# A change to a kernel

A Trainium2 kernel in Tile for eight cores. Each change is traced through the code before it is run; then its result is given, and at the end why.

## The inputs

From the reference program:

~~~python
D_MODEL = 1024
BATCH = 1
SEQ = 256
DEPTH = 2
RMS_EPS = 1e-6
MASK_VALUE = -1e30
LB_FLOOR = 1e-20
ATT_DK = 64
ATT_HEADS = D_MODEL // (2 * ATT_DK)
ATT_DV = 2 * ATT_DK
ATT_QK_WIDTH = ATT_HEADS * 2 * ATT_DK
ATT_V_WIDTH = ATT_HEADS * ATT_DV
ATT_BLOCK = 128
POOL_WINDOWS = (2, 4, 8, 16)
POOL_GROUPS = 4
POOL_WIDTH = D_MODEL
POOL_GW = POOL_WIDTH // POOL_GROUPS
HGRN_DK = 128
HGRN_DV = 128
HGRN_HEADS = D_MODEL // HGRN_DV
HGRN_K_WIDTH = HGRN_HEADS * HGRN_DK
HGRN_V_WIDTH = HGRN_HEADS * HGRN_DV
HGRN_CHUNK = 64
N_BRANCHES = 3
IN_SIZES = (ATT_QK_WIDTH, ATT_QK_WIDTH, ATT_V_WIDTH, POOL_WIDTH,
            HGRN_K_WIDTH, HGRN_K_WIDTH, HGRN_V_WIDTH, HGRN_V_WIDTH, N_BRANCHES * D_MODEL)
IN_COLS = sum(IN_SIZES)
PEER_HEADS = 8
PEER_DQ = 256
PEER_DHALF = PEER_DQ // 2
PEER_NKEYS = 128
PEER_NEXPERTS = PEER_NKEYS * PEER_NKEYS
PEER_TOPK = 16
PEER_TOKEN_BLOCK = 128
kernel_name = "hybrid_diffattn_pool_hgrn2_peer_adaln"
_drawn_inputs = setup_float32
def setup_float32(seed: int = 0) -> dict:
    key = jax.random.key(0)
    ks = jax.random.split(key, 19)
    D = D_MODEL
    def nrm(k, shape, scale):
        return jax.random.normal(k, shape, jnp.float32) * scale
    return {
        "x": nrm(ks[0], (BATCH, SEQ, D), 1.0),
        "c": nrm(ks[1], (BATCH, D), 1.0),
        "ada_w": nrm(ks[2], (DEPTH, D, 6 * D), 0.5 * D ** -0.5),
        "ada_b": nrm(ks[3], (DEPTH, 6 * D), 0.02),
        "norm_mix_g": 1.0 + nrm(ks[4], (DEPTH, D), 0.05),
        "w_in": nrm(ks[5], (DEPTH, D, IN_COLS), D ** -0.5),
        "diff_lambda": nrm(ks[6], (DEPTH, 4, ATT_DK), 0.1),
        "diff_subln_g": 1.0 + nrm(ks[7], (DEPTH, ATT_DV), 0.05),
        "pool_w": nrm(ks[8], (DEPTH, POOL_GROUPS, POOL_GW, POOL_GW), POOL_GW ** -0.5),
        "pool_scale": 1.0 + nrm(ks[9], (DEPTH, POOL_WIDTH), 0.05),
        "hgrn_lower_bounds": 1.0 + nrm(ks[10], (DEPTH, HGRN_K_WIDTH), 0.1),
        "hgrn_norm_g": 1.0 + nrm(ks[11], (DEPTH, HGRN_DV), 0.05),
        "w_out": nrm(ks[12], (DEPTH, D, D), D ** -0.5),
        "norm_ffn_g": 1.0 + nrm(ks[13], (DEPTH, D), 0.05),
        "peer_w_query": nrm(ks[14], (DEPTH, D, PEER_HEADS * PEER_DQ), D ** -0.5),
        "peer_sub_keys": nrm(ks[15], (DEPTH, 2, PEER_NKEYS, PEER_DHALF), PEER_DHALF ** -0.5),
        "peer_u": nrm(ks[16], (DEPTH, PEER_NEXPERTS, D), D ** -0.5),
        "peer_v": nrm(ks[17], (DEPTH, PEER_NEXPERTS, D), 1.0),
        "final_g": 1.0 + nrm(ks[18], (D,), 0.05),
    }
def setup_float32(seed=0):
    import zlib
    import numpy as np
    out = dict(_drawn_inputs(seed))
    spreads = {}
    factors = {'hgrn_lower_bounds': 26.098}
    for name, (base, spread) in spreads.items():
        noise = np.random.default_rng([zlib.crc32(name.encode()), seed]).standard_normal(out[name].shape)
        drawn = base * np.exp(spread * noise) if base else spread * noise
        out[name] = __import__('jax').numpy.asarray(drawn.astype(out[name].dtype))
    for name, factor in factors.items():
        out[name] = (out[name] * factor).astype(out[name].dtype)
    return out
def setup_inputs():
    return {k: jnp.asarray(v).astype(jnp.bfloat16) for k, v in setup_float32(0).items()}
~~~

## The kernel

This version passes the check below. Parts that the changes do not touch are left out, as marked.

~~~python
import math
import numpy as np
import ml_dtypes
import concourse.bass as bass
from concourse import mybir
ALL = ("core_a", "core_b", "hbm")
RG = [list(range(8))]
F32 = mybir.dt.float32
BF = mybir.dt.bfloat16
U32 = mybir.dt.uint32
AF = mybir.ActivationFunctionType
OP = mybir.AluOpType
AX = mybir.AxisListType
NLAYER = 2
EPS = 1e-6
LN_SHIFT = 32
LN_OFF = LN_SHIFT * math.log(2.0)
def input_shard_spec():
    return {
        "ada_w": (None, None, ALL),
        "ada_b": (None, ALL),
        "pool_w": (None, ("core_a", "core_b"), None, "hbm"),
        "pool_scale": (None, ALL),
        "hgrn_lower_bounds": (None, ALL),
        "w_out": (None, None, ALL),
        "peer_w_query": (None, None, ALL),
        "peer_u": (None, ALL, None),
        "peer_v": (None, ALL, None),
    }
# ... lines 30 to 56 left out
def kernel(tc, ins, outs):
    nc = tc.nc
    V, S, G, T, D = nc.vector, nc.scalar, nc.gpsimd, nc.tensor, nc.sync
# ... lines 60 to 68 left out
    t_iota = nc.inline_tensor(np.tile(np.arange(128, dtype=np.float32), (128, 1)).astype(bfn), name="t_iota")
    t_iota16 = nc.inline_tensor(np.tile(np.arange(16, dtype=np.float32), (128, 1)), name="t_iota16")
    from contextlib import ExitStack
    with ExitStack() as es:
        cst = es.enter_context(tc.tile_pool(name="cst", bufs=1))
        wp = es.enter_context(tc.tile_pool(name="wp", bufs=1))
        w2 = es.enter_context(tc.tile_pool(name="w2", bufs=2))
        up = es.enter_context(tc.tile_pool(name="up", bufs=4))
        ap_ = es.enter_context(tc.tile_pool(name="act", bufs=1))
        sm = es.enter_context(tc.tile_pool(name="sm", bufs=1))
        pp = es.enter_context(tc.tile_pool(name="ps", bufs=5, space=bass.MemoryType.PSUM))
        ptp = es.enter_context(tc.tile_pool(name="pt", bufs=1, space=bass.MemoryType.PSUM))
        pup = es.enter_context(tc.tile_pool(name="pu", bufs=2, space=bass.MemoryType.PSUM))
        def ps(shape=(128, 512)):
            return pp.tile([128, 512], F32, name="ps", tag="ps")
        def pt():
            return ptp.tile([128, 1024], BF, name="pt", tag="pt")
        def pu():
            return pup.tile([128, 1024], BF, name="pu", tag="pu")
        def pua():
            return pup.tile([128, 512], F32, name="pua", tag="pu")
        def gather(dst, src, **kw):
            with tc.collective(replica_groups=RG, shared_outs=[dst], sems=1) as cc:
                (r,) = cc.sems
                cc.remote_dma_broadcast_einops(dst, src, remote_sem=r, **kw)
                cc.wait_inc(r, 16, acquire=[dst])
        SYNC = mybir.DependencyInfo(mybir.DependencyClass.Sync, mybir.DependencyReason.DATA)
        NOSYNC = mybir.DependencyInfo(mybir.DependencyClass.NoSync, mybir.DependencyReason.DATA)
        def after(inst, other, info=SYNC):
            tc.add_manual_dep(inst.ins, other.ins.name, info, reason="order")
        es.enter_context(tc.manual_schedule(engines={mybir.EngineType.SP}))
        R_C, R_MG, R_FG, R_FIN, R_AB, R_PS, R_LB, R_HG, R_SG = 0, 8, 24, 40, 48, 60, 62, 64, 66
        NR = 68
        eyeb = cst.tile([128, 128], BF, name="eyeb")
        rows = cst.tile([128, 128], BF, name="rows")
        V.memset(rows[:], 0.0)
        S.dma_start(out=rows[R_C:R_C + 8, :], in_=ins["c"][:, :].rearrange("o (c p) -> (o c) p", p=128))
        S.dma_start(out=eyeb[:], in_=t_eyeb[:, :])
        S.dma_start(out=rows[R_AB:R_AB + 12, :], in_=ins["ada_b"][:, :].rearrange("l (c p) -> (l c) p", p=128))
        S.dma_start(out=rows[R_MG:R_MG + 16, :], in_=ins["norm_mix_g"][:, :].rearrange("l (c p) -> (l c) p", p=128))
        xt = ap_.tile([128, 2, 1024], BF, name="xt", tag="mga")
        S.dma_start(out=xt[:], in_=ins["x"][0].rearrange("(a p) d -> p a d", p=128))
# ... lines 111 to 116 left out
        adw = wp.tile([128, NLAYER, 8, 768], BF, name="adw", tag="v")
        def load_ada(l, gate=None):
            d = D.dma_start(out=adw[:, l], in_=ins["ada_w"][l].rearrange("(c p) n -> p c n", p=128))
            if gate is not None:
                after(d, gate)
        load_ada(0)
        pid = nc.sync.partition_id()
        xo = cst.tile([128, 2, 128], BF, name="xo")
        D.dma_start(out=xo[:], in_=ins["x"][0, :, bass.ds(pid * 128, 128)].rearrange("(a p) d -> p a d", p=128))
        pm = cst.tile([128, 8], F32, name="pm")
        D.dma_start(out=pm[:], in_=t_pm[bass.ds(pid, 1)].rearrange("o p f -> (o p) f"))
        WIN = [("hf", 5120), ("hq", 4096), ("aq", 0), ("ak", 1024), ("hg", 7168),
               ("z0", 8192), ("z1", 9216), ("z2", 10240), ("av", 2048), ("pp", 3072), ("pp2", 0), ("hi", 6144)]
        def load_wz(l, wz, lo, hi, gate=None):
            for i in (0, 1, 2, 3, 8, 9, 11, 4, 5, 6, 7)[lo:hi]:
                nm, off = WIN[i]
                n = 256 if nm == "pp" else 128
                o = (pid // 2) * 256 + off if nm == "pp" else pid * 128 + off
                d = D.dma_start(out=wz[:, :, i * 128:i * 128 + n],
                                in_=ins["w_in"][l, :, bass.ds(o, n)].rearrange("(c p) n -> p c n", p=128))
                if gate is not None:
                    after(d, gate)
                    gate = None
        def load_mix_small(l, w):
            w["pw"] = w2.tile([128, 2, 128], BF, name="pw", tag="pw")
            D.dma_start(out=w["pw"][:], in_=ins["pool_w"][l, 0].rearrange("(c p) n -> p c n", p=128))
            w["wo"] = w2.tile([128, 8, 128], BF, name="wo", tag="wo")
            D.dma_start(out=w["wo"][:], in_=ins["w_out"][l].rearrange("(c p) n -> p c n", p=128))
        def load_q():
            wq = ap_.tile([128, NLAYER, 8, 256], BF, name="wq", tag="ge")
            for l in range(NLAYER):
                W[l]["wq"] = wq[:, l]
                D.dma_start(out=wq[:, l], in_=ins["peer_w_query"][l].rearrange("(c p) n -> p c n", p=128))
                W[l]["sk"] = w2.tile([128, 2, 128], BF, name="sk", tag="sk")
                D.dma_start(out=W[l]["sk"][:], in_=ins["peer_sub_keys"][l].rearrange("h k d -> k h d"))
        def load_u(l, w, gate=None):
            w["us"] = wp.tile([128, 16, 1024], BF, name=f"u{l}", tag="u")
            for e in range(0, 16, 2):
                d = D.dma_start(out=w["us"][:, e:e + 2, :], in_=ins["peer_u"][l, e * 128:(e + 2) * 128, :].rearrange("(a b) d -> b a d", b=128))
                if gate is not None:
                    after(d, gate)
                    gate = None
        def load_v(l, w, lo, hi, gate=None):
            if lo == 0:
                w["v"] = wp.tile([128, 16, 1024], BF, name=f"v{l}", tag="v")
            for e in range(2 * lo, 2 * hi, 2):
                d = D.dma_start(out=w["v"][:, e:e + 2, :], in_=ins["peer_v"][l, e * 128:(e + 2) * 128, :].rearrange("(a b) d -> b a d", b=128))
                if gate is not None:
                    after(d, gate)
                    gate = None
        W = [dict(), dict()]
        W[0]["wz"] = wp.tile([128, 8, 1536], BF, name="wz0", tag="wz")
        load_wz(0, W[0]["wz"], 0, 2)
        load_q()
        ones32 = cst.tile([128, 128], F32, name="ones32")
        V.memset(ones32[:], 1.0)
        onesm = cst.tile([128, 128], BF, name="onesm")
        V.memset(onesm[:], 1.0 / 128)
        ones1 = cst.tile([128, 1], BF, name="ones1")
        V.memset(ones1[:], 1.0)
        one32 = cst.tile([128, 1], F32, name="one32")
        V.memset(one32[:], 1.0)
        e1 = cst.tile([128, 16], F32, name="e1")
        V.memset(e1[:], math.e)
        epst = cst.tile([128, 1], F32, name="epst")
        V.memset(epst[:], EPS)
        lnoff = cst.tile([128, 256], F32, name="lnoff")
# ... lines 184 to 187 left out
        cols = cst.tile([128, NR], F32, name="cols")
        V.tensor_copy(cols[:], ptr[:, 0:NR])
        ce = cst.tile([128, 8], F32, name="ce")
# ... lines 191 to 193 left out
        cact = cst.tile([128, 8], BF, name="cact")
        V.tensor_tensor(cact[:], ce[:], cols[:, R_C:R_C + 8], OP.mult)
        adao = cst.tile([128, NLAYER, 6], F32, name="adao")
        adall = cst.tile([128, NLAYER, 48], F32, name="adall")
        ad1 = cst.tile([128, NLAYER, 2, 8], F32, name="ad1")
        own = cst.tile([128, NLAYER, 4], F32, name="own")
        def ada_mm(l, gate=None):
            pa = pua() if gate else ps()
            for i in range(6):
                for k in range(8):
                    m_ = T.matmul(pa[:, i:i + 1], lhsT=adw[:, l, k, i * 128:(i + 1) * 128], rhs=cact[:, k:k + 1], start=(k == 0), stop=(k == 7))
                    if gate is not None and i + k == 0:
                        after(m_, gate, NOSYNC)
            return V.tensor_tensor(adao[:, l, :], pa[:, 0:6], cols[:, R_AB + 6 * l:R_AB + 6 * l + 6], OP.add)
        def ada_gather(l):
            gat = cst.tile([128, 8, 6], F32, name=f"adgat{l}")
            gather(gat[:], adao[:, l, :], repeat="R p f -> S p R f")
            return gat
        def ada_post(l, gat):
            V.tensor_copy(adall[:, l, :], gat[:].rearrange("p r f -> p (r f)"))
            for n, (scb, rg) in enumerate(((8, R_MG), (32, R_FG))):
                V.scalar_tensor_tensor(ad1[:, l, n, :], adall[:, l, scb:scb + 8], 1.0, cols[:, rg + 8 * l:rg + 8 * l + 8], OP.add, OP.mult)
            tmp = cst.tile([128, 4, 8], F32, name=f"owt{l}")
            for i, src in enumerate((ad1[:, l, 0, :], ad1[:, l, 1, :], adall[:, l, 16:24], adall[:, l, 40:48])):
                V.tensor_tensor(tmp[:, i, :], src, pm[:], OP.mult)
            V.tensor_reduce(own[:, l, :], tmp[:], AX.X, OP.add)
# ... lines 220 to 222 left out
        bias_t = cst.tile([128, 384], F32, name="bias_t")
        D.dma_start(out=bias_t[:], in_=t_bias[bass.ds(pid, 1)].rearrange("o p f -> (o p) f"))
        band = cst.tile([128, 2, 256], BF, name="band")
        D.dma_start(out=band[:], in_=t_band[bass.ds(pid, 1)].rearrange("o p (a f) -> (o p) a f", a=2))
        masks = cst.tile([128, 8, 128], BF, name="masks")
        D.dma_start(out=masks[:], in_=t_masks[:, :, :])
        lamt = sm.tile([128, NLAYER, 2, 2, 64], BF, name="lamt", tag="lg", bufs=2)
        D.dma_start(out=lamt[:], in_=ins["diff_lambda"][:, :, :].rearrange("l (a b) d -> l a b d", a=2).unsqueeze(0).broadcast_to([128, NLAYER, 2, 2, 64]))
        eye32 = cst.tile([128, 128], F32, name="eye32")
        D.dma_start(out=eye32[:], in_=t_eye[:, :])
        iota = cst.tile([128, 128], BF, name="iota")
        D.dma_start(out=iota[:], in_=t_iota[:, :])
        iota16 = cst.tile([128, 16], F32, name="iota16")
        D.dma_start(out=iota16[:], in_=t_iota16[:, :])
        fin = cst.tile([128, 1], F32, name="fin")
        fint = cst.tile([128, 8], F32, name="fint")
        V.tensor_tensor(fint[:], cols[:, R_FIN:R_FIN + 8], pm[:], OP.mult)
        V.tensor_reduce(fin[:], fint[:], AX.X, OP.add)
        lamp = sm.tile([128, NLAYER, 2, 64], F32, name="lamp", tag="lg", bufs=2)
        V.tensor_tensor(lamp[:], lamt[:, :, :, 0, :], lamt[:, :, :, 1, :], OP.mult)
        lams = cst.tile([128, NLAYER, 2], F32, name="lams")
        V.tensor_reduce(lams[:], lamp[:], AX.X, OP.add)
        S.activation(lams[:], lams[:], AF.Exp)
        nlam = cst.tile([128, NLAYER], F32, name="nlam")
        sgain = cst.tile([128, NLAYER], F32, name="sgain")
# ... lines 248 to 251 left out
        lbv = cst.tile([128, NLAYER], F32, name="lbv")
        lbm = cst.tile([128, NLAYER], F32, name="lbm")
        lb1 = cst.tile([128, NLAYER], F32, name="lb1")
        lmx = cst.tile([128, 1], F32, name="lmx")
        V.tensor_reduce(lmx[:], cols[:, R_LB:R_LB + 2], AX.X, OP.max, negate=True)
        lbe = cst.tile([128, 2], F32, name="lbe")
        lbs = cst.tile([128, 1], F32, name="lbs")
# ... lines 259 to 264 left out
        xj = sm.tile([128, 256], F32, name="xj", tag="xj", bufs=2)
# ... lines 266 to 269 left out
        st = {}
        def norm_first():
            hT = ap_.tile([128, 8, 256], BF, name="hT", tag="hT")
            for a in range(2):
                ss = sm.tile([128, 1], F32, name="ss", tag="ss")
                sq = ap_.tile([128, 1024], BF, name="sqx", tag="gr")
                S.activation(sq[:], xt[:, a, :], AF.Square, accum_out=ss[:])
                S.activation(ss[:], ss[:], AF.Ln, scale=1.0 / 1024, bias=epst[:, 0:1])
                S.activation(ss[:], ss[:], AF.Exp, scale=-0.5)
                xn = ap_.tile([128, 1024], BF, name="xn", tag="gs")
                V.tensor_scalar(xn[:], xt[:, a, :], ss[:, 0:1], None, OP.mult)
                p = pu()
                for c in range(8):
                    T.transpose(p[:, c * 128:(c + 1) * 128], xn[:, c * 128:(c + 1) * 128], eyeb[:])
                for c in range(8):
                    if (c + a) % 2:
                        st["h0"] = S.activation(hT[:, c, a * 128:(a + 1) * 128], p[:, c * 128:(c + 1) * 128], AF.Identity,
                                     scale=ad1[:, 0, 0, c:c + 1], bias=adall[:, 0, c:c + 1])
                    else:
                        V.tensor_scalar(hT[:, c, a * 128:(a + 1) * 128], p[:, c * 128:(c + 1) * 128],
                                        ad1[:, 0, 0, c:c + 1], adall[:, 0, c:c + 1], OP.mult, OP.add)
            return hT
        def ssq_cols(sq, dst):
            p = ps()
            for a in range(2):
                T.matmul(p[:, a:a + 1], lhsT=sq[:, a * 128:(a + 1) * 128], rhs=ones1[:], start=True, stop=True)
            V.tensor_copy(dst[:, 0:2], p[:, 0:2])
            V.tensor_tensor(dst[:, 2:4], p[:, 0:2], dst[:, 0:2], OP.subtract)
        def rstd_tok(q4, gelu=False):
            rt = sm.tile([128, 2], F32, name="rt", tag="rt")
            V.tensor_reduce(rt[:], q4.rearrange("p r (h a) -> p a r h", h=2), AX.XY, OP.add)
            ln = S.activation(rt[:], rt[:], AF.Ln, scale=1.0 / 1024, bias=epst[:, 0:1])
            if "gelu" in st:
                pl = S.preload_act_table_set("natural_log_exp_and_others")
                after(pl, st.pop("gelu"), NOSYNC)
                after(ln, pl, NOSYNC)
            st["rt"] = S.activation(rt[:], rt[:], AF.Exp, scale=-0.5)
            if gelu:
                pl = S.preload_act_table_set("gelu_and_others")
                after(pl, st["rt"], NOSYNC)
                st["gl"] = pl
            return rt
        def norm_exchange(x, l, n, w=None):
            msg = sm.tile([128, 260], BF, name="msg", tag="msg")
            sq = sm.tile([128, 256], BF, name="sq", tag="sq")
            S.activation(sq[:], x[:], AF.Square)
            V.tensor_scalar(msg[:, 0:256], x[:], own[:, l, n:n + 1], None, OP.mult)
            ssq_cols(sq, msg[:, 256:260])
            rec = ap_.tile([128, 8, 260], BF, name="rec", tag="gs")
            gather(rec[:], msg[:], repeat="R p f -> S p R f")
            if n == 1:
                msl = sm.tile([128, 256], BF, name="msl", tag="msl")
                V.scalar_tensor_tensor(msl[:], x[:], own[:, l, n:n + 1], msg[:, 0:256], OP.mult, OP.subtract)
                rlo = ap_.tile([128, 8, 256], BF, name="rlo", tag="gr")
                gather(rlo[:], msl[:], repeat="R p f -> S p R f")
                if l == 0:
                    st["gat"] = ada_gather(1)
            pq = []
            def scores(a):
                pq.append(ps())
                i = 0
                for lhs, wi in ((rec, 0), (rec, 1), (rlo, 0)):
                    for k in range(8):
                        st["sc"] = T.matmul(pq[a][:, 0:256], lhsT=lhs[:, k, a * 128:(a + 1) * 128], rhs=w["ws"][:, wi, k, :], start=(i == 0), stop=(i == 23))
                        i += 1
            if n == 1:
                scores(0)
            rt = rstd_tok(rec[:, :, 256:260], gelu=(n == 1))
            pr = ps()
            for a in range(2):
                dg = sm.tile([128, 128], F32, name="dg", tag="dg", bufs=2)
                V.tensor_scalar(dg[:], eye32[:], rt[:, a:a + 1], None, OP.mult)
                T.matmul(pr[:, a * 128:(a + 1) * 128], lhsT=ones32[:], rhs=dg[:], start=True, stop=True)
            rb = sm.tile([128, 256], F32, name="rb", tag="rb")
            V.tensor_copy(rb[:], pr[:, 0:256])
            if n == 1:
                scores(1)
                pq.append(rt)
            if n == 0:
                return rec, rb, rt
            hT = ap_.tile([128, 8, 256], BF, name="hT", tag="hT")
            shb = 24
            for c in range(8):
                ht = sm.tile([128, 256], F32, name="ht", tag="ht", bufs=4)
                (V if c < 2 else G).tensor_tensor(ht[:], rec[:, c, 0:256], rb[:], OP.mult)
                S.activation(hT[:, c, :], ht[:], AF.Identity, bias=adall[:, l, shb + c:shb + c + 1])
            return hT, pq, rb
        def head_norm(po, gain, gate, name):
            sq = sm.tile([128, 256], BF, name="hsq", tag="hsq", bufs=2)
            S.activation(sq[:], po[:, 0:256], AF.Square)
            p2 = ps()
            T.matmul(p2[:, 0:256], lhsT=onesm[:], rhs=sq[:], start=True, stop=True)
            r = sm.tile([128, 256], F32, name="hr", tag="hr", bufs=2)
            S.activation(r[:], p2[:, 0:256], AF.Ln, bias=epst[:, 0:1])
            S.activation(r[:], r[:], AF.Exp, scale=-0.5)
            gr = sm.tile([128, 256], F32, name="hgr", tag="hgr", bufs=2)
            V.tensor_tensor(gr[:], r[:], gate, OP.mult)
            o = sm.tile([128, 256], F32, name=name, tag=name)
            V.scalar_tensor_tensor(o[:], po[:, 0:256], gain, gr[:], OP.mult, OP.mult)
            return o
        def mixer(l, hT, w, rb, rt):
            wz = w["wz"]
            def zT(i, dst):
                for k in range(8):
                    st["z"] = T.matmul(dst, lhsT=wz[:, k, i * 128:(i + 1) * 128], rhs=hT[:, k, 0:256], start=(k == 0), stop=(k == 7))
            def scaled(dst, src):
                V.tensor_tensor(dst.rearrange("p (a b) -> p a b", a=2), src[:].rearrange("p (a b) -> p a b", a=2),
                                rb[:].unsqueeze(1).broadcast_to([128, 2, 256]), OP.mult)
# ... lines 378 to 380 left out
            zc = ap_.tile([128, 512], F32, name="zc", tag="q2a")
            if rb is None:
                V.tensor_scalar(zc[:], pfq[:], -44.0, None, OP.max)
            else:
                scaled(zc[:], pfq)
                for i in range(2):
                    V.tensor_scalar(zc[:, i * 256:(i + 1) * 256], zc[:, i * 256:(i + 1) * 256], w["shc"][:, i:i + 1], -44.0, OP.add, OP.max)
            ee = ap_.tile([128, 512], F32, name="ee", tag="q2b" if rb is None else "hT")
            rr = ap_.tile([128, 512], F32, name="rr", tag="q2c")
            for h in range(2):
# ... lines 391 to 394 left out
                if h == 0:
                    ff = ap_.tile([128, 256], F32, name="ff", tag="ff")
                    V.tensor_scalar(ff[:], rr[:, 0:256], lb1[:, l:l + 1], lbm[:, l:l + 1], OP.mult, OP.add)
                    S.activation(ff[:], ff[:], AF.Ln, scale=float(2.0 ** LN_SHIFT))
                    bc = ap_.tile([128, 256], F32, name="bc", tag="bc")
                    V.tensor_tensor_scan(bc[:], ff[:], lnoff[:], 0.0, OP.add, OP.subtract)
            kk = ap_.tile([128, 256], BF, name="kk", tag="kk")
            V.scalar_tensor_tensor(kk[:], ee[:, 0:256], lb1[:, l:l + 1], rr[:, 0:256], OP.mult, OP.mult)
            qq = ap_.tile([128, 256], BF, name="qq", tag="qq")
            G.tensor_tensor(qq[:], zc[:, 256:512], rr[:, 256:512], OP.mult)
            X = ap_.tile([128, 8, 256], BF, name="X", tag="gr")
            for li, B in enumerate((256, 128, 64, 32, 16, 8, 4, 2)):
                h = B // 2
                nb = 256 // B
                dd = sm.tile([128, 256], F32, name="dd", tag="dd", bufs=2)
                b3 = bc[:].rearrange("p (n b) -> p n b", b=B)
                d3 = dd[:].rearrange("p (n b) -> p n b", b=B)
                mid = b3[:, :, h - 1:h].broadcast_to([128, nb, h])
                eng = G if li in (2, 5) else V
                eng.tensor_tensor(d3[:, :, 0:h], mid, b3[:, :, 0:h], OP.subtract)
                eng.tensor_tensor(d3[:, :, h:B], b3[:, :, h:B], mid, OP.subtract)
                ed = sm.tile([128, 256], BF, name="ed", tag="ed", bufs=2)
                S.activation(ed[:], dd[:], AF.Exp)
                for hh, src in ((0, kk), (1, qq)):
                    eng2 = V if hh == 0 else G
                    sl = slice(hh * h, hh * h + h)
                    eng2.tensor_tensor(X[:, li, :].rearrange("p (n b) -> p n b", b=B)[:, :, sl],
# ... lines 422 to 426 left out
            qm = ap_.tile([128, 2, 256], BF, name="qm", tag="qm")
            G.memset(qm[:], 0.0)
            km = ap_.tile([128, 256], BF, name="km", tag="km")
            if rb is None:
                S.copy(qm[0:64, 0, :], pqk[0:64, 0:256])
                S.copy(qm[64:128, 1, :], pqk[64:128, 0:256])
                V.tensor_copy(km[:], pqk[:, 256:512])
            else:
                zs = sm.tile([128, 512], F32, name="zs", tag="lg", bufs=2)
# ... lines 436 to 439 left out
            zv = ap_.tile([128, 2, 512], BF, name="zv", tag="zv")
            for a in range(2):
                pv = ps()
                for k in range(8):
                    zm = T.matmul(pv[:], lhsT=hT[:, k, a * 128:(a + 1) * 128], rhs=wz[:, k, 1024:1536], start=(k == 0), stop=(k == 7))
                if rb is None:
                    S.copy(zv[:, a, :], pv[:])
                else:
                    V.scalar_tensor_tensor(zv[:, a, :], pv[:], rt[:, a:a + 1], w["shv"][:], OP.mult, OP.add)
            aT = ap_.tile([128, 3, 128], BF, name="aT", tag="aT")
            pa = pt()
            for qt in range(2):
                n = 128 * (qt + 1)
                psc = ps()
                for m in range(2):
                    T.matmul(psc[:, m * n:(m + 1) * n], lhsT=qm[:, m, qt * 128:(qt + 1) * 128], rhs=km[:, 0:n], start=True, stop=True)
                lg = sm.tile([128, 2, 256], F32, name="lg", tag="lg", bufs=2)
                V.scalar_tensor_tensor(lg[:, :, 0:n], psc[:, 0:2 * n].rearrange("p (m n) -> p m n", m=2), 0.125,
                                       bias_t[:, (0 if qt == 0 else 128):(128 if qt == 0 else 384)].unsqueeze(1).broadcast_to([128, 2, n]), OP.mult, OP.add)
                mx = sm.tile([128, 2], F32, name="mx", tag="mx", bufs=2)
                V.tensor_reduce(mx[:], lg[:, :, 0:n], AX.X, OP.max, negate=True)
                sme = sm.tile([128, 2], F32, name="sme", tag="sme", bufs=2)
                for m in range(2):
# ... lines 463 to 465 left out
                aa = sm.tile([128, 256], BF, name="aa", tag="aa", bufs=2)
                V.tensor_scalar(lg[:, 1, 0:n], lg[:, 1, 0:n], sme[:, 1:2], None, OP.mult)
                V.scalar_tensor_tensor(aa[:, 0:n], lg[:, 0, 0:n], sme[:, 0:1], lg[:, 1, 0:n], OP.mult, OP.add)
                for kt in range(qt + 1):
                    j = qt + kt
                    T.transpose(pa[:, j * 128:(j + 1) * 128], aa[:, kt * 128:(kt + 1) * 128], eyeb[:])
            S.copy(aT[:].rearrange("p a b -> p (a b)"), pa[:, 0:384])
            sig = ap_.tile([128, 4, 256], F32, name="sig", tag="ge")
            gz = ap_.tile([128, 4, 256], F32, name="gz", tag="gz")
            for half in range(2):
# ... lines 476 to 478 left out
                gv = gz[:, 2 * half:2 * half + 2, :].rearrange("p a b -> p (a b)")
                if rb is None:
                    V.tensor_scalar(gv, pg[:], -44.0, None, OP.max)
                else:
                    scaled(gv, pg)
                    for i in range(2 * half, 2 * half + 2):
# ... lines 485 to 490 left out
                S.activation(sl2, sl2, AF.Exp, scale=-1.0)
            hgs = ap_.tile([128, 256], F32, name="hgs", tag="hgs")
            G.tensor_tensor(hgs[:], gz[:, 0, :], sig[:, 0, :], OP.mult)
            g2r = ap_.tile([128, 256], F32, name="g2r", tag="g2r")
            G.tensor_tensor(g2r[:], hgs[:], sig[:, 3, :], OP.mult)
            if l == 0:
                peer_prep(0, W[0], st["z"])
                ada_mm(1, st["z"])
                peer_prep(1, W[1])
            aM = ap_.tile([128, 2, 8, 128], BF, name="aM", tag="gs")
            for a in range(2):
                ts = slice(a * 128, (a + 1) * 128)
                for hf in range(2):
                    pm_ = ps()
                    for j in range(4):
                        li = hf * 4 + j
                        if li < 7:
                            T.matmul(pm_[:, j * 128:(j + 1) * 128], lhsT=X[:, li + 1, ts], rhs=X[:, li + 1, ts], start=True, stop=True)
                        else:
                            T.matmul(pm_[:, j * 128:(j + 1) * 128], lhsT=kk[:, ts], rhs=qq[:, ts], start=True, stop=True)
                    V.tensor_tensor(aM[:, a, hf * 4:hf * 4 + 4, :], pm_[:].rearrange("p (a b) -> p a b", a=4), masks[:, hf * 4:hf * 4 + 4, :], OP.mult)
            px = ps()
            T.matmul(px[:, 0:128], lhsT=X[:, 0, 0:128], rhs=X[:, 0, 128:256], start=True, stop=True)
            aX = ap_.tile([128, 128], BF, name="aX", tag="aX")
            V.tensor_copy(aX[:], px[:, 0:128])
            pr = ps()
            for a in range(2):
                o_ = pr[:, a * 128:(a + 1) * 128]
                if a == 1:
                    T.matmul(o_, lhsT=zv[:, 0, 384:512], rhs=aX[:], start=True, stop=False)
                for li in range(8):
                    T.matmul(o_, lhsT=zv[:, a, 384:512], rhs=aM[:, a, li, :], start=(a == 0 and li == 0), stop=(li == 7))
            po = ps()
            T.matmul(po[:, 0:128], lhsT=zv[:, 0, 0:128], rhs=aT[:, 0, :], start=True, stop=True)
            T.matmul(po[:, 128:256], lhsT=zv[:, 0, 0:128], rhs=aT[:, 1, :], start=True, stop=False)
            T.matmul(po[:, 128:256], lhsT=zv[:, 1, 0:128], rhs=aT[:, 2, :], start=False, stop=True)
            ppd = ps()
            for cc in range(2):
                for a in range(2):
                    T.matmul(ppd[:, cc * 256:(cc + 1) * 256], lhsT=zv[:, a, 128 + cc * 128:256 + cc * 128], rhs=band[:, a, :], start=(a == 0), stop=(a == 1))
            pld = ap_.tile([128, 2, 256], BF, name="pld", tag="pld")
            S.copy(pld[:].rearrange("p a b -> p (a b)"), ppd[:])
            ppy = ps()
            for cc in range(2):
                T.matmul(ppy[:, 0:256], lhsT=w["pw"][:, cc, :], rhs=pld[:, cc, :], start=(cc == 0), stop=(cc == 1))
            oa = head_norm(po, sgain[:, l:l + 1], sig[:, 1, :], "oa")
            op_ = sm.tile([128, 256], F32, name="op_", tag="op_")
            V.scalar_tensor_tensor(op_[:], ppy[:, 0:256], cols[:, R_PS + l:R_PS + l + 1], sig[:, 2, :], OP.mult, OP.mult)
            G.tensor_tensor(oa[:], oa[:], op_[:], OP.add)
            orr = head_norm(pr, cols[:, R_HG + l:R_HG + l + 1], g2r[:], "orr")
            mg = ap_.tile([128, 256], BF, name="mg", tag="mg")
            st["mg"] = V.tensor_tensor(mg[:], oa[:], orr[:], OP.add)
            mga = ap_.tile([128, 8, 256], BF, name="mga", tag="mga")
            gather(mga[:], mg[:], repeat="R p f -> S p R f")
            py = ps()
            for k in range(8):
                st["py"] = T.matmul(py[:, 0:256], lhsT=w["wo"][:, k, :], rhs=mga[:, k, :], start=(k == 0), stop=(k == 7))
            score_shift(l, w)
            return py
        def sh_parts(l, off):
            shh = sm.tile([128, 2, 8], BF, name="shh", tag="shh", bufs=2)
            V.tensor_copy(shh[:, 0, :], adall[:, l, off:off + 8])
            V.tensor_tensor(shh[:, 1, :], adall[:, l, off:off + 8], shh[:, 0, :], OP.subtract)
            return shh
        def shift_z(l, w, g1, g2):
            shh = sh_parts(l, 0)
            p = pua()
            for k in range(8):
                mm_ = T.matmul(p[0:2, :], lhsT=shh[:, :, k], rhs=w["wz"][:, k, 1024:1536], start=(k == 0), stop=(k == 7))
                if k == 0:
                    after(mm_, g1, NOSYNC)
            shs = sm.tile([2, 512], F32, name="shvs", tag="shvs")
            S.copy(shs[:], p[0:2, :])
            p = pua()
            for i in range(8):
                for k in range(8):
                    mm_ = T.matmul(p[:, 2 * i:2 * i + 2], lhsT=w["wz"][:, k, i * 128:(i + 1) * 128], rhs=shh[:, :, k], start=(k == 0), stop=(k == 7))
                    if i + k == 0:
                        after(mm_, g2, NOSYNC)
            w["shc"] = cst.tile([128, 8], F32, name="shc")
            V.tensor_reduce(w["shc"][:], p[:, 0:16].rearrange("p (a b) -> p a b", b=2), AX.X, OP.add)
            p = pua()
            T.matmul(p[:], lhsT=ones32[0:2, :], rhs=shs[:], start=True, stop=True)
            w["shv"] = ap_.tile([128, 512], F32, name="shv", tag="q2b")
            S.copy(w["shv"][:], p[:])
        def peer_prep(l, w, gate=None):
            pk = pu()
            for h in range(2):
                tr = T.transpose(pk[:, h * 128:(h + 1) * 128], w["sk"][:, h, :], eyeb[:])
                if gate is not None and h == 0:
                    after(tr, gate, NOSYNC)
            skT = ap_.tile([128, 2, 128], BF, name="skT", tag="skT")
            S.copy(skT[:].rearrange("p a b -> p (a b)"), pk[:, 0:256])
            wqT = ap_.tile([128, 2, 8, 128], BF, name="wqT", tag=("mga", "gs")[l])
            for h in range(2):
                p = pu()
                for k in range(8):
                    T.transpose(p[:, k * 128:(k + 1) * 128], w["wq"][:, k, h * 128:(h + 1) * 128], eyeb[:])
                (S.copy if h else V.tensor_copy)(wqT[:, h].rearrange("p a b -> p (a b)"), p[:])
            ws = w["ws"] = ap_.tile([128, 2, 8, 256], BF, name="ws", tag="ws", bufs=2)
            for k2 in range(4):
                p = pua()
                for j in range(2):
                    for h in range(2):
                        last = T.matmul(p[:, j * 256 + h * 128:j * 256 + (h + 1) * 128], lhsT=wqT[:, h, k2 * 2 + j, :], rhs=skT[:, h, :], start=True, stop=True)
                hi, lo = (ws[:, i, 2 * k2:2 * k2 + 2, :].rearrange("p a b -> p (a b)") for i in range(2))
                S.copy(hi, p[:])
                V.tensor_tensor(lo, p[:], hi, OP.subtract)
            return last
        def score_shift(l, w):
            shh = sh_parts(l, 24)
            p = pua()
            for i in range(16):
                m_ = T.matmul(p[0:2, 0:256], lhsT=shh[:, :, i % 8], rhs=w["ws"][:, i // 8, i % 8, :], start=(i == 0), stop=(i == 15))
                if i == 0:
                    after(m_, st["py"], NOSYNC)
            shs = sm.tile([2, 256], F32, name="shs", tag="shs")
            S.copy(shs[:], p[0:2, 0:256])
            T.matmul(p[:, 256:512], lhsT=ones32[0:2, :], rhs=shs[:], start=True, stop=True)
            w["shs"] = sm.tile([128, 256], F32, name="shsb", tag="shsb")
            S.copy(w["shs"][:], p[:, 256:512])
        def peer(l, hT, pq, rb, w, x1):
            sc = ap_.tile([128, 4, 128], F32, name="sc", tag="q2a")
# ... lines 614 to 616 left out
            for a in range(16):
                p = pu()
                for c in range(8):
                    tr = T.transpose(p[:, c * 128:(c + 1) * 128], us[:, a, c * 128:(c + 1) * 128], eyeb[:])
                    if c == 0 and a > 5:
                        after(tr, st["py"] if a < 12 else st["sc"], NOSYNC)
                (S.copy if a % 2 or a > 11 else V.tensor_copy)(us[:, a, :], p[:])
            ge = ap_.tile([128, 16, 256], BF, name="ge", tag="ge")
            def uact(lo, hi, bank, gate=None):
                for a2 in range(lo, hi):
                    pa = bank()
                    for j in range(2):
                        a = a2 * 2 + j
                        for k in range(8):
                            um = T.matmul(pa[:, j * 256:(j + 1) * 256], lhsT=us[:, a, k * 128:(k + 1) * 128], rhs=hT[:, k, :], start=(k == 0), stop=(k == 7))
                            if k == 0:
                                after(um, st["sc"], NOSYNC)
                    gl = S.activation(ge[:, a2 * 2:a2 * 2 + 2, :].rearrange("p a t -> p (a t)"), pa[:], AF.Gelu)
                    if gate is not None:
                        after(gl, gate, NOSYNC)
                return um, gl
            uact(0, 5, ps)
            def top16(src, vals, idxs, n):
                s2 = sm.tile([128, 128], F32, name="s2", tag="s2", bufs=2)
                V.max(vals[:, 0:8], src)
                V.match_replace(s2[:, 0:n], vals[:, 0:8], src, -3e38)
                V.max(vals[:, 8:16], s2[:, 0:n])
                V.max_index(idxs[:, 0:8], vals[:, 0:8], src)
                return V.max_index(idxs[:, 8:16], vals[:, 8:16], s2[:, 0:n])
            def route(a):
                val = sm.tile([128, 2, 16], F32, name="val", tag="val", bufs=2)
                idx = sm.tile([128, 2, 16], U32, name="idx", tag="idx", bufs=2)
                top = sm.tile([128, 16], F32, name="top", tag="top", bufs=2)
                pos = sm.tile([128, 16], U32, name="pos", tag="pos", bufs=2)
                pck = sm.tile([128, 3, 16], BF, name="pck", tag="pck", bufs=2)
                for h in range(2):
                    top16(sc[:, a * 2 + h, :], val[:, h, :], idx[:, h, :], 128)
                cand = sm.tile([128, 112], F32, name="cand", tag="cand", bufs=2)
                cd = V.tensor_tensor(cand[:, 0:64].rearrange("p (i j) -> p i j", j=16), val[:, 0, 0:4].unsqueeze(2).broadcast_to([128, 4, 16]),
                                val[:, 1, :].unsqueeze(1).broadcast_to([128, 4, 16]), OP.add)
                if a == 1:
                    after(cd, st["ol"], NOSYNC)
                V.tensor_tensor(cand[:, 64:112].rearrange("p (i j) -> p i j", j=4), val[:, 0, 4:16].unsqueeze(2).broadcast_to([128, 12, 4]),
                                val[:, 1, 0:4].unsqueeze(1).broadcast_to([128, 12, 4]), OP.add)
                idf = sm.tile([128, 2, 16], BF, name="idf", tag="idf", bufs=2)
                V.tensor_copy(idf[:], idx[:])
                top16(cand[:], top[:], pos[:], 112)
                p4 = sm.tile([128, 2, 16], U32, name="p4", tag="p4", bufs=2)
                V.tensor_scalar(p4[:, 0, :], pos[:], 4, None, OP.logical_shift_right)
                V.tensor_scalar(p4[:, 1, :], pos[:], 2, None, OP.logical_shift_right)
                ij = sm.tile([128, 2, 16], F32, name="ij", tag="ij", bufs=2)
                V.scalar_tensor_tensor(ij[:, 0, :], p4[:, 1, :], -12.0, p4[:, 0, :], OP.add, OP.max)
                mm = sm.tile([128, 16], F32, name="mm", tag="mm", bufs=2)
# ... lines 670 to 672 left out
                nm = sm.tile([128, 1], F32, name="nm", tag="nm", bufs=2)
                V.tensor_scalar(nm[:], top[:, 0:1], -0.5, None, OP.mult)
                th = sm.tile([128, 16], F32, name="th", tag="th", bufs=2)
                st["th"] = S.activation(th[:], top[:], AF.Tanh, scale=0.5, bias=nm[:, 0:1])
                dn = sm.tile([128, 16], F32, name="dn", tag="dn", bufs=2)
                V.tensor_scalar(dn[:], th[:], -1.0, 1.0, OP.mult, OP.add)
                V.reciprocal(dn[:], dn[:])
                es_ = sm.tile([128, 1], F32, name="es_", tag="es_", bufs=2)
# ... lines 681 to 683 left out
                eq = sm.tile([128, 2, 16, 16], BF, name="eq", tag="dd", bufs=2)
# ... lines 685 to 692 left out
                pks = sm.tile([16, 3, 128], BF, name="pks", tag="pks", bufs=2)
                V.tensor_copy(pks[:].rearrange("p a b -> p (a b)"), ptk[0:16, 0:384])
                rk = sm.tile([128, 3, 16], BF, name="rk", tag="rk", bufs=2)
                gather(rk[:], pks[:], rearrange="R k f (S t) -> S (R k) f t")
                return rk
            def rows_hot(a, rk):
                ahl = sm.tile([128, 3, 16], U32, name="ahl", tag="ahl", bufs=2)
# ... lines 700 to 704 left out
                oh = sm.tile([128, 16, 16], BF, name="oh", tag="oh", bufs=2)
                ol = sm.tile([128, 16, 8], BF, name="ol", tag="ol", bufs=2)
# ... lines 707 to 709 left out
                if a == 0:
                    oha = ap_.tile([128, 4, 4, 128], BF, name="oha", tag="gs")
                    tl = [oha[:, i] for i in range(4)]
                else:
                    tl = [sm.tile([128, 4, 128], BF, name="ohA", tag=("hr", "dd")[i % 2], bufs=2)[:] for i in range(4)]
# ... lines 715 to 720 left out
            def gates(a, rk, tl):
                gs = ap_.tile([128, 128, 16], BF, name=f"gs{a}", tag=("gz", "gs")[a])
                for t4 in range(4):
                    tt = slice(t4 * 4, t4 * 4 + 4)
                    pg = ps()
                    ohB = sm.tile([128, 4, 128], BF, name="ohB", tag="hgr", bufs=2)
                    hb = V.tensor_tensor(ohB[:], iota[:].unsqueeze(1).broadcast_to([128, 4, 128]), rk[:, 1, tt].unsqueeze(2).broadcast_to([128, 4, 128]), OP.is_equal)
                    if a == 0:
                        after(hb, st["pck"], NOSYNC)
                    for j in range(4):
                        T.matmul(pg[:, j * 128:(j + 1) * 128], lhsT=ohB[:, j, :], rhs=tl[t4][:, j, :], start=True, stop=True)
                    S.copy(gs[:, :, tt].rearrange("p a t -> p t a"), pg[:].rearrange("p (t a) -> p t a", t=4))
                gr = ap_.tile([128, 8, 16, 16], BF, name=f"gr{a}", tag=("gr", "mga")[a])
                gather(gr[:].rearrange("p r a t -> p r (a t)"), gs[:].rearrange("p (s a) t -> p s (a t)", s=8), rearrange="R p S f -> S p R f")
                return gr
            with tc.high_priority():
                rk0 = route(0)
# ... lines 738 to 743 left out
            xn = sm.tile([128, 256], F32, name="xj", tag="xj", bufs=2)
            for a in range(2):
                for a4 in range(4):
                    s = slice(a4 * 4, a4 * 4 + 4)
                    wm = V.tensor_tensor(ge[:, s, a * 128:(a + 1) * 128].rearrange("p a (r t) -> p a r t", r=8),
                                         ge[:, s, a * 128:(a + 1) * 128].rearrange("p a (r t) -> p a r t", r=8),
                                         grs[a][:, :, s, :].rearrange("p r a t -> p a r t"), OP.mult)
            if l + 1 < NLAYER:
                ada_post(1, st["gat"])
                load_wz(l + 1, W[l + 1]["wz"], 5, 12, gate=wm)
                load_mix_small(l + 1, W[l + 1])
            pors = []
            for a in range(2):
                ts = slice(a * 128, (a + 1) * 128)
                pv = [ps(), ps()]
                for e in range(16):
                    for hf in range(2):
                        vm = T.matmul(pv[hf][:], lhsT=ge[:, e, ts], rhs=w["v"][:, e, hf * 512:(hf + 1) * 512], start=(e == 0), stop=(e == 15))
                po = sm.tile([128, 8, 128], BF, name="po", tag="lg", bufs=2)
                st["gelu"] = S.copy(po[:, 0:4, :].rearrange("p a b -> p (a b)"), pv[0][:])
                after(V.tensor_copy(po[:, 4:8, :].rearrange("p a b -> p (a b)"), pv[1][:]), wm, NOSYNC)
                por = ap_.tile([128, 8, 128], BF, name="por", tag=("q2b", "q2c")[a])
                gather(por[:], po[:], rearrange="R p S f -> S p R f")
                pors.append(por)
            for a in range(2):
                ts = slice(a * 128, (a + 1) * 128)
                psu = ps()
                for r in range(8):
                    pm = T.matmul(psu[:, 0:128], lhsT=pors[a][:, r, :], rhs=eyeb[:], start=(r == 0), stop=(r == 7))
                    if r == 0:
                        after(pm, vm, NOSYNC)
                V.scalar_tensor_tensor(xn[:, ts], psu[:, 0:128], own[:, l, 3:4], x1[:, ts], OP.mult, OP.add)
            st["psu"] = pm
            st["vm"] = vm
            return xn
        load_ada(1)
        load_u(0, W[0])
        for l in range(NLAYER):
            if l == 0:
                hT = norm_first()
            else:
                shift_z(l, W[l], st["vm"], st["psu"])
                hT, rbz, rtz = norm_exchange(xj, l, 0)
                load_u(l, W[l], st["rt"])
                load_v(l, W[l], 0, 8)
            py = mixer(l, hT, W[l], *((None, None) if l == 0 else (rbz, rtz)))
            x1 = sm.tile([128, 256], F32, name="x1", tag="x1")
            st["x1"] = V.scalar_tensor_tensor(x1[:], py[:, 0:256], own[:, l, 2:3], xj[:], OP.mult, OP.add)
            hT2, pq, rb2 = norm_exchange(x1, l, 1, W[l])
            if l + 1 < NLAYER:
                W[l + 1]["wz"] = wp.tile([128, 8, 1536], BF, name="wz1", tag="wz")
                load_v(l, W[l], 0, 8, st["rt"])
            xj = peer(l, hT2, pq, rb2, W[l], x1)
        msg = sm.tile([128, 260], BF, name="msgf", tag="msg")
        xs = sm.tile([128, 256], F32, name="xs", tag="xs")
        V.tensor_scalar(xs[:], xj[:], fin[:, 0:1], None, OP.mult)
        pf = ps()
        for a in range(2):
            T.transpose(pf[:, a * 128:(a + 1) * 128], xs[:, a * 128:(a + 1) * 128], eye32[:])
        S.copy(msg[:, 0:256], pf[:, 0:256])
        sq = sm.tile([128, 256], BF, name="sq", tag="sq")
        S.activation(sq[:], xj[:], AF.Square)
        ssq_cols(sq, msg[:, 256:260])
        rec = ap_.tile([128, 8, 260], BF, name="recf", tag="gs")
        gather(rec[:], msg[:, 0:260], repeat="R p f -> S p R f")
        rt = rstd_tok(rec[:, :, 256:260])
        ob = ap_.tile([128, 2, 8, 128], BF, name="ob", tag="mga")
        for a in range(2):
            if a == 0:
                V.tensor_scalar(ob[:, a], rec[:, :, a * 128:(a + 1) * 128], rt[:, a:a + 1], None, OP.mult)
            else:
                S.activation(ob[:, a], rec[:, :, a * 128:(a + 1) * 128], AF.Copy, scale=rt[:, a:a + 1])
            D.dma_start(out=outs[0][0, a * 128:(a + 1) * 128, :], in_=ob[:, a].rearrange("p r d -> p (r d)"))
~~~

## The check

Each version is built for the chip and then run in the instruction-level simulator with its race detector on. The run must end, and the outputs must be finite and agree with the reference within bounds. A version can fail by a data race, a semaphore race, a deadlock, NaN or inf, wrong values, a read of memory that it has not written, or a refusal by the build. The simulator fills memory that was never written with NaN and refuses most reads of bytes that still belong to an earlier tile. Tile gives a tile its slot at its first write; tiles of one tag take their slots in the order in which the code first writes them, while other ready work may be reordered; a deadlock over slots is found when the kernel is built.

## Change 1, to the kernel above

~~~diff
--- before.py
+++ after.py
@@ -143,7 +143,7 @@
             w["wo"] = w2.tile([128, 8, 128], BF, name="wo", tag="wo")
             D.dma_start(out=w["wo"][:], in_=ins["w_out"][l].rearrange("(c p) n -> p c n", p=128))
         def load_q():
-            wq = ap_.tile([128, NLAYER, 8, 256], BF, name="wq", tag="ge")
+            wq = wp.tile([128, 16, 1024], BF, name="wq", tag="u")[:, 0:4, :].rearrange("p a b -> p (a b)").rearrange("p (l c n) -> p l c n", l=NLAYER, c=8)
             for l in range(NLAYER):
                 W[l]["wq"] = wq[:, l]
                 D.dma_start(out=wq[:, l], in_=ins["peer_w_query"][l].rearrange("(c p) n -> p c n", p=128))
@@ -350,7 +350,7 @@
             hT = ap_.tile([128, 8, 256], BF, name="hT", tag="hT")
             shb = 24
             for c in range(8):
-                ht = sm.tile([128, 256], F32, name="ht", tag="ht", bufs=4)
+                ht = sm.tile([128, 256], F32, name="ht", tag=("hgr", "hr")[c % 2], bufs=2)
                 (V if c < 2 else G).tensor_tensor(ht[:], rec[:, c, 0:256], rb[:], OP.mult)
                 S.activation(hT[:, c, :], ht[:], AF.Identity, bias=adall[:, l, shb + c:shb + c + 1])
             return hT, pq, rb
@@ -358,7 +358,7 @@
             sq = sm.tile([128, 256], BF, name="hsq", tag="hsq", bufs=2)
             S.activation(sq[:], po[:, 0:256], AF.Square)
             p2 = ps()
-            T.matmul(p2[:, 0:256], lhsT=onesm[:], rhs=sq[:], start=True, stop=True)
+            st["p2"] = T.matmul(p2[:, 0:256], lhsT=onesm[:], rhs=sq[:], start=True, stop=True)
             r = sm.tile([128, 256], F32, name="hr", tag="hr", bufs=2)
             S.activation(r[:], p2[:, 0:256], AF.Ln, bias=epst[:, 0:1])
             S.activation(r[:], r[:], AF.Exp, scale=-0.5)
@@ -494,9 +494,9 @@
             g2r = ap_.tile([128, 256], F32, name="g2r", tag="g2r")
             G.tensor_tensor(g2r[:], hgs[:], sig[:, 3, :], OP.mult)
             if l == 0:
-                peer_prep(0, W[0], st["z"])
+                prep_turn(0, W[0], st["z"])
+                prep_turn(1, W[1], st["z"])
                 ada_mm(1, st["z"])
-                peer_prep(1, W[1])
             aM = ap_.tile([128, 2, 8, 128], BF, name="aM", tag="gs")
             for a in range(2):
                 ts = slice(a * 128, (a + 1) * 128)
@@ -540,6 +540,8 @@
             orr = head_norm(pr, cols[:, R_HG + l:R_HG + l + 1], g2r[:], "orr")
             mg = ap_.tile([128, 256], BF, name="mg", tag="mg")
             st["mg"] = V.tensor_tensor(mg[:], oa[:], orr[:], OP.add)
+            if l == 0:
+                prep_scores(0, w, st["p2"])
             mga = ap_.tile([128, 8, 256], BF, name="mga", tag="mga")
             gather(mga[:], mg[:], repeat="R p f -> S p R f")
             py = ps()
@@ -573,30 +575,32 @@
             T.matmul(p[:], lhsT=ones32[0:2, :], rhs=shs[:], start=True, stop=True)
             w["shv"] = ap_.tile([128, 512], F32, name="shv", tag="q2b")
             S.copy(w["shv"][:], p[:])
-        def peer_prep(l, w, gate=None):
+        def prep_turn(l, w, gate):
             pk = pu()
             for h in range(2):
                 tr = T.transpose(pk[:, h * 128:(h + 1) * 128], w["sk"][:, h, :], eyeb[:])
-                if gate is not None and h == 0:
+                if h == 0:
                     after(tr, gate, NOSYNC)
-            skT = ap_.tile([128, 2, 128], BF, name="skT", tag="skT")
-            S.copy(skT[:].rearrange("p a b -> p (a b)"), pk[:, 0:256])
-            wqT = ap_.tile([128, 2, 8, 128], BF, name="wqT", tag=("mga", "gs")[l])
+            w["skT"] = ap_.tile([128, 2, 128], BF, name="skT", tag=f"skT{l}")
+            S.copy(w["skT"][:].rearrange("p a b -> p (a b)"), pk[:, 0:256])
+            w["wqT"] = ap_.tile([128, 2, 8, 128], BF, name="wqT", tag=f"wqT{l}")
             for h in range(2):
                 p = pu()
                 for k in range(8):
                     T.transpose(p[:, k * 128:(k + 1) * 128], w["wq"][:, k, h * 128:(h + 1) * 128], eyeb[:])
-                (S.copy if h else V.tensor_copy)(wqT[:, h].rearrange("p a b -> p (a b)"), p[:])
+                (S.copy if h else V.tensor_copy)(w["wqT"][:, h].rearrange("p a b -> p (a b)"), p[:])
+        def prep_scores(l, w, gate):
             ws = w["ws"] = ap_.tile([128, 2, 8, 256], BF, name="ws", tag="ws", bufs=2)
             for k2 in range(4):
                 p = pua()
                 for j in range(2):
                     for h in range(2):
-                        last = T.matmul(p[:, j * 256 + h * 128:j * 256 + (h + 1) * 128], lhsT=wqT[:, h, k2 * 2 + j, :], rhs=skT[:, h, :], start=True, stop=True)
+                        m_ = T.matmul(p[:, j * 256 + h * 128:j * 256 + (h + 1) * 128], lhsT=w["wqT"][:, h, k2 * 2 + j, :], rhs=w["skT"][:, h, :], start=True, stop=True)
+                        if j + h == 0:
+                            after(m_, gate, NOSYNC)
                 hi, lo = (ws[:, i, 2 * k2:2 * k2 + 2, :].rearrange("p a b -> p (a b)") for i in range(2))
                 S.copy(hi, p[:])
                 V.tensor_tensor(lo, p[:], hi, OP.subtract)
-            return last
         def score_shift(l, w):
             shh = sh_parts(l, 24)
             p = pua()
@@ -782,6 +786,7 @@
             if l == 0:
                 hT = norm_first()
             else:
+                prep_scores(l, W[l], st["vm"])
                 shift_z(l, W[l], st["vm"], st["psu"])
                 hT, rbz, rtz = norm_exchange(xj, l, 0)
                 load_u(l, W[l], st["rt"])
~~~

### Trace

1. Diff in order.
 - load_q: `wq` moves from `ap_` tag "ge" to the first four rows of a [128,16,1024] tile in `wp` tag "u", bufs=1.
 - norm_exchange: `ht` drops its own tag (bufs=4) and alternates between "hgr" and "hr", bufs=2 each.
 - head_norm: `st["p2"]` records the matmul.
 - mixer: two `prep_turn` calls, then `ada_mm`; `prep_scores(0, …)` follows `st["mg"]`.
 - peer_prep is split. `skT{l}` and `wqT{l}` get four new tags in `ap_`; the "mga" and "gs" uses go.
 - Main loop: `prep_scores(1, …)` before `shift_z`, gated on `st["vm"]`.

2. Shape of the new `wq`. Slice [128,4,1024] flattens to 4096 elements, and 2·8·256 = 4096. `w["wq"][:, k, h*128:(h+1)*128]` stays inside one layer's [8,256]. The DMA writes all 8 chunks of both layers before any transpose, so the view is fully written.

3. Does tag "u" with one slot deadlock? `load_u(0, W[0])` stands in the code before `mixer(0)`, yet `prep_turn` reads `wq` in the mixer. SP is scheduled manually, so `u0`'s first DMA holds SP until the transposes of both layers are done. Those transposes need `w["sk"]` and `w["wq"]` (load_q, earlier on SP), `eyeb` (S queue), `st["z"]` and "pu" slots. `ada_mm(1)` needs `load_ada(1)`, which is printed before `load_u(0)`. No printed SP load stands between `load_u(0)` and the mixer, and no gather is printed in the mixer before `prep_turn`. The remaining layer 0 `load_wz` call is in left-out lines, but nothing is left out between `load_ada(1)` and the loop, so it likely does not sit behind `load_u(0)`. The wait therefore ends.

4. `ht` in shared tags. Trips c=0,2,4,6 take "hgr", c=1,3,5,7 take "hr"; c=4 needs the slot of c=0, freed by the `AF.Identity` activation of c=0. Both tags already have 1024-byte slots. The earlier `hr`/`hgr` of head_norm are last read before `mg`, which precedes this exchange through the gather. The later `ohB`/`ohA` come after in code. No cycle.

5. `ws` order. At l=0 `prep_scores(0, w, st["p2"])` writes `w["ws"]` before `score_shift(0)` and the scores; at l=1 it is written at the loop top before both readers. `st["p2"]` then names the second head_norm's matmul, set four lines above. `st["vm"]` is set at the end of `peer(0)`. Both gates point backward on TensorE.

6. PSUM. Each `pua()` in prep_scores fills four 128-column regions, [0:512], all `start=True, stop=True`, so clearing bits of the bank harms no open sum. "pu" has two slots; k2=0..3 alternate, each freed by `S.copy` and the subtract. The turn transposes write 8·128 bf16 = 2048 bytes, one bank. In the prep_scores matmuls, `lhsT` and `rhs` are both SBUF bf16. Legal.

7. Space. New: `skT` gains 512 bytes and the `wqT` pair gains 8192; `ht` returns 4096. Neither "mga", "gs" nor "ge" shrinks, since `mga` (4096), `rec` (4160) and `ge` (8192) still set their maxima. The net is +4608 bytes per partition, so the total is needed.

8. `wp`: "v" 32768, "u" 32768, "wz" 24576 = 90112. `w2`: 2·(512+2048+512) = 6144. `cst`, printed tiles padded to 32 bytes: about 10432 (largest: masks 2048, bias_t 1536, band 1024, lnoff 1024).

9. `ap_`: mga 4096, hT 4096, gr 4096, gs 4160, q2a/b/c 6144, ff 1024, bc 1024, kk 512, qq 512, qm 1024, km 512, zv 2048, aT 768, ge 8192, gz 4096, hgs 1024, g2r 1024, aX 256, pld 1024, mg 512 = 46144. Then ws 2·8192 = 16384, skT 1024, wqT 8192: 71744.

10. `sm`:
 - lg 4096, xj 2048, ss and rt 64, msg 544, sq 512, msl 512, dg 1024, rb 1024 = 9824.
 - hsq 1024, hr 2048, hgr 2048, oa/op_/orr 3072, dd 2048, ed 1024 = 11264.
 - mx/sme 128, aa 1024, shh 64, shvs 2048, shs 1024, shsb 1024, s2 1024 = 6336.
 - the small route tiles (val through es_) 3008; pks 1536, rk 192, ahl 384, oh 1024, ol 512 = 3648; xs and x1 2048.
 - Sum 36128. The [2,512] and [16,…] tiles count in full, since a tile on fewer partitions still reserves its bytes on all 128.

11. Total: 90112 + 6144 + 10432 + 71744 + 36128 = 214560 bytes. The Trainium skill's SBUF page gives 224 KiB active on trn2 less 16 KiB of descriptor scratch, about 208 KiB = 212992. The excess is 1568 bytes. Before the change the same sum is 209952, which fits with 3040 to spare, consistent with a passing kernel. Could the count be too high? If the two `adgat` and two `owt` tiles share slots, only 320 bytes return. Tiles in left-out lines can only add. The exact limit rests on that "about", and the excess is under one percent.

12. Weighing. Steps 3 to 6 close on dataflow: the riskiest new access, `u0` over `wq`, is held by the slot release after both `prep_turn` calls. The space sum does not close: dropping `ht` repays 4096 of 8704 bytes, where only 3040 were spare. The forecast is a refusal of the build for lack of SBUF, before anything runs, with the approximate limit as the remaining doubt.

Verdict before the run: the build refuses it (chance of passing: 36 in 100).

### Result

The version was refused by the build.

~~~text
ValueError: Not enough space for pool "sm" with 35.28125 kb per partition, max_allocated=0 in MemoryType.SB. There was 33.59375 kb per partition left
Pool allocated at kernel.py:88
~~~

## Trying a fix

Steps 7 to 12 found it: the message's 35.28125 kb is step 10's 36128 bytes, against 34400 left, so 1728 are missing. One `wqT` must leave its own 4096-byte slot; `wqT` of layer 0 fits tag "hT", idle between the last `zT` and the second `norm_exchange`.

~~~diff
--- before.py
+++ after.py
@@ -584,5 +584,5 @@
             w["skT"] = ap_.tile([128, 2, 128], BF, name="skT", tag=f"skT{l}")
             S.copy(w["skT"][:].rearrange("p a b -> p (a b)"), pk[:, 0:256])
-            w["wqT"] = ap_.tile([128, 2, 8, 128], BF, name="wqT", tag=f"wqT{l}")
+            w["wqT"] = ap_.tile([128, 2, 8, 128], BF, name="wqT", tag=("hT", "wqT1")[l])
             for h in range(2):
                 p = pu()
~~~

The activation pool shrinks by 4096 bytes, so 38496 remain for the 36128 of "sm", 2368 to spare. `prep_turn(0)` stands after every layer 0 read of the first `hT`, and `prep_scores(0)` reads the tile before the next `hT` is written, so the slots form no cycle. The remaining risk is a fault the build had not reached, such as `u0` waiting on SP for both turns of `wq`; step 3 argues that this wait ends. Chance of passing: 85 in 100.

The patched version passed the check.

The run confirms that the pools fit and that no second fault was hidden; it was not run on a chip. The patch cures the fault and gives up one private slot: the next `hT` waits for `prep_scores(0, …)`. "the second `norm_exchange`" is false: layer 0 calls it once, with n=1. "must leave" is too strong: any 1728 bytes freed would do.

## Why change 1 failed

Space in SBUF decides it: slots of all tags stay reserved together, and the pools must fit the partition, a limit that the build enforces. Before the change `wqT` borrowed tags "mga" and "gs", whose sizes `mga` and `rec` set anyway, and `skT` had one 512-byte tag. Taking the shortfall from step 7's net growth of 4608 bytes, the earlier kernel had 2880 spare.

On a chip. The build refuses this version, so no program exists and nothing reaches a chip.

The trace in hindsight. The forecast was right, and by the true cause. Steps 7 to 11 decided it.

Step 11, "The excess is 1568 bytes": the message gives 1728. Step 11, "3040 to spare", repeated in step 12: 1728 short after a growth of 4608 means 2880 spare. The 160 bytes lie outside `sm`, in left-out tiles or in the approximate limit; the message does not say which.

Step 3's words on the remaining `load_wz` call rested on left-out lines. The result settles step 12's doubt: the pools do not fit, though the message does not print the limit itself. The deadlock question of step 3 closes with the pass of the patched version, which leaves `wq`, `u0` and their order on SP as the change has them.

To carry over. When a change gives tiles their own tags instead of borrowed ones in a kernel near the SBUF limit, add up every pool in bytes; when it also lengthens a tile's life, check whether an existing tag of at least the tile's size is idle over that life.
